# Feed-forward gate and up projections rewritten as paired seven-product block multiplications, with the down projection in two halves and the tile pools resized

A Trainium2 kernel in Tile, reviewed for correctness before it was run.

## The reference

~~~python
import jax, jax.numpy as jnp
from jax import lax
import numpy as np
D_MODEL = 1024
BATCH = 1
SEQ = 512
DEPTH = 2
RET_HEADS = 4
RET_DK = 128
RET_DV = 256
RET_QK = RET_HEADS * RET_DK
RET_V = RET_HEADS * RET_DV
RET_CHUNK = 128
ROPE_BASE = 10000.0
SB_HEADS = 8
SB_DH = 64
SB_W = SB_HEADS * SB_DH
SB_BLOCK = 128
FF = ((8 * D_MODEL + 3 * 256 - 1) // (3 * 256)) * 256
NORM_EPS = 1e-6
IN_SPLITS = (RET_QK, RET_QK, RET_V, RET_V, SB_W, SB_W, SB_W, D_MODEL, D_MODEL)
IN_COLS = sum(IN_SPLITS)
kernel_name = "hybrid_retention_stickbreaking_gated"
def _rmsnorm(x, g):
    x32 = x.astype(jnp.float32)
    y = x32 * lax.rsqrt(jnp.mean(x32 * x32, axis=-1, keepdims=True) + NORM_EPS)
    return (y * g.astype(jnp.float32)).astype(x.dtype)
def _split_cols(p):
    offs = np.cumsum(IN_SPLITS)[:-1].tolist()
    return jnp.split(p, offs, axis=-1)
def _rope(x):
    S, d = x.shape[1], x.shape[-1]
    half = d // 2
    pos = jnp.arange(S, dtype=jnp.float32)
    inv = 1.0 / (ROPE_BASE ** (jnp.arange(half, dtype=jnp.float32) / half))
    ang = pos[:, None] * inv[None, :]
    cos = jnp.cos(ang)[None, :, None, :]
    sin = jnp.sin(ang)[None, :, None, :]
    x32 = x.astype(jnp.float32)
    x1, x2 = x32[..., :half], x32[..., half:]
    return jnp.concatenate([x1 * cos - x2 * sin, x1 * sin + x2 * cos], axis=-1)
def _retention_chunkwise(q, k, v):
    B, S, H, DK = q.shape
    DV = v.shape[-1]
    C = RET_CHUNK
    N = S // C
    log_g = jnp.log1p(-jnp.exp2(-5.0 - jnp.arange(H, dtype=jnp.float32)))
    q = q.reshape(B, N, C, H, DK)
    k = k.reshape(B, N, C, H, DK)
    v = v.reshape(B, N, C, H, DV)
    i = jnp.arange(C, dtype=jnp.float32)
    diff = i[:, None] - i[None, :]
    dec = jnp.where(diff[None] >= 0,
                    jnp.exp(log_g[:, None, None] * jnp.maximum(diff, 0.0)[None]), 0.0)
    scores = jnp.einsum('bnihd,bnjhd->bnhij', q, k) * dec[None, None]
    o_intra = jnp.einsum('bnhij,bnjhe->bnihe', scores, v)
    k_dec = jnp.exp(log_g[:, None] * (C - 1.0 - i)[None, :])
    kv = jnp.einsum('bnjhd,hj,bnjhe->nbhde', k, k_dec, v)
    chunk_dec = jnp.exp(log_g * C)[None, :, None, None]
    def step(R, kv_n):
        return chunk_dec * R + kv_n, R
    _, R_prev = lax.scan(step, jnp.zeros((B, H, DK, DV), jnp.float32), kv)
    q_dec = jnp.exp(log_g[:, None] * (i + 1.0)[None, :])
    o_cross = jnp.einsum('bnihd,nbhde,hi->bnihe', q, R_prev, q_dec)
    return (o_intra + o_cross).reshape(B, S, H, DV)
def _head_norm(y):
    mu = jnp.mean(y, axis=-1, keepdims=True)
    var = jnp.mean(jnp.square(y - mu), axis=-1, keepdims=True)
    return (y - mu) * lax.rsqrt(var + NORM_EPS)
def _stick_breaking(q, k, v):
    B, S, H, d = q.shape
    scale = d ** -0.5
    outs = []
    for blk in range(S // SB_BLOCK):
        start, end = blk * SB_BLOCK, (blk + 1) * SB_BLOCK
        qb = q[:, start:end]
        kk = k[:, :end]
        vv = v[:, :end]
        z = jnp.einsum('bqhd,bkhd->bhqk', qb, kk).astype(jnp.float32) * scale
        q_pos = start + jnp.arange(SB_BLOCK)
        k_pos = jnp.arange(end)
        mask = (k_pos[None, :] < q_pos[:, None])[None, None]
        log_beta = jax.nn.log_sigmoid(z)
        log_one_minus = jnp.where(mask, jax.nn.log_sigmoid(-z), 0.0)
        suffix = lax.cumsum(log_one_minus, axis=3, reverse=True) - log_one_minus
        A = jnp.where(mask, jnp.exp(log_beta + suffix), 0.0)
        outs.append(jnp.einsum('bhqk,bkhd->bqhd', A.astype(v.dtype), vv))
    return jnp.concatenate(outs, axis=1)
def _mixer(h, w_in, w_ret_o, w_sb_o, w_out):
    B, S, _ = h.shape
    proj = jnp.einsum('bsd,df->bsf', h, w_in)
    rq, rk, rv, rg, sq, sk, sv, gr, gs = _split_cols(proj)
    rq = _rope(rq.reshape(B, S, RET_HEADS, RET_DK))
    rk = _rope(rk.reshape(B, S, RET_HEADS, RET_DK)) * (RET_DK ** -0.5)
    rv = rv.reshape(B, S, RET_HEADS, RET_DV).astype(jnp.float32)
    ret = _head_norm(_retention_chunkwise(rq, rk, rv)).reshape(B, S, RET_V).astype(h.dtype)
    ret = ret * jax.nn.silu(rg)
    ret = jnp.einsum('bsv,vd->bsd', ret, w_ret_o)
    sb = _stick_breaking(sq.reshape(B, S, SB_HEADS, SB_DH),
                         sk.reshape(B, S, SB_HEADS, SB_DH),
                         sv.reshape(B, S, SB_HEADS, SB_DH)).reshape(B, S, SB_W)
    sb = jnp.einsum('bsv,vd->bsd', sb, w_sb_o)
    merged = jax.nn.sigmoid(gr) * ret + jax.nn.sigmoid(gs) * sb
    return jnp.einsum('bsd,de->bse', merged, w_out)
def _swiglu(h, w_gate_up, w_down):
    gu = jnp.einsum('bsd,df->bsf', h, w_gate_up)
    g, u = gu[..., :FF], gu[..., FF:]
    return jnp.einsum('bsf,fd->bsd', jax.nn.silu(g) * u, w_down)
def setup_inputs(seed: int = 0) -> dict:
    key = jax.random.key(seed)
    ks = jax.random.split(key, 10)
    f32 = jnp.float32
    def w(k, shape, fan_in):
        return jax.random.normal(k, shape, f32) * (fan_in ** -0.5)
    return {
        "x": jax.random.normal(ks[0], (BATCH, SEQ, D_MODEL), f32),
        "norm_mix": 1.0 + 0.02 * jax.random.normal(ks[1], (DEPTH, D_MODEL), f32),
        "w_in": w(ks[2], (DEPTH, D_MODEL, IN_COLS), D_MODEL),
        "w_ret_o": w(ks[3], (DEPTH, RET_V, D_MODEL), RET_V),
        "w_sb_o": w(ks[4], (DEPTH, SB_W, D_MODEL), SB_W),
        "w_out": w(ks[5], (DEPTH, D_MODEL, D_MODEL), D_MODEL),
        "norm_ffn": 1.0 + 0.02 * jax.random.normal(ks[6], (DEPTH, D_MODEL), f32),
        "w_gate_up": w(ks[7], (DEPTH, D_MODEL, 2 * FF), D_MODEL),
        "w_down": w(ks[8], (DEPTH, FF, D_MODEL), FF),
        "norm_final": 1.0 + 0.02 * jax.random.normal(ks[9], (D_MODEL,), f32),
    }
def reference(x, norm_mix, w_in, w_ret_o, w_sb_o, w_out, norm_ffn, w_gate_up, w_down, norm_final):
    h = x
    for layer in range(DEPTH):
        hn = _rmsnorm(h, norm_mix[layer])
        h = h + _mixer(hn, w_in[layer], w_ret_o[layer], w_sb_o[layer], w_out[layer])
        hn = _rmsnorm(h, norm_ffn[layer])
        h = h + _swiglu(hn, w_gate_up[layer], w_down[layer])
    return _rmsnorm(h, norm_final)
_drawn_inputs = setup_inputs
def setup_inputs(seed=0):
    import zlib
    import numpy as np
    out = dict(_drawn_inputs(seed))
    spreads = {}
    factors = {'norm_ffn': 2.759, 'norm_final': 2.853}
    for name, (base, spread) in spreads.items():
        noise = np.random.default_rng([zlib.crc32(name.encode()), seed]).standard_normal(out[name].shape)
        drawn = base * np.exp(spread * noise) if base else spread * noise
        out[name] = __import__('jax').numpy.asarray(drawn.astype(out[name].dtype))
    for name, factor in factors.items():
        out[name] = (out[name] * factor).astype(out[name].dtype)
    return out
~~~

## The kernel before

This version passed the check below.

~~~python
from contextlib import ExitStack
import numpy as np
import concourse.bass as bass
import concourse.tile as tile
from concourse import mybir
from concourse._compat import with_exitstack
F32 = mybir.dt.float32
F32R = mybir.dt.float32r
I32 = mybir.dt.int32
BF16 = mybir.dt.bfloat16
AF = mybir.ActivationFunctionType
ALU = mybir.AluOpType
P = 128
D = 1024
T = 512
L = 2
KC = D // P
NT = T // P
RH, DK, DV = 4, 128, 256
SH, SD = 8, 64
FF = 2816
NF = FF // P
EPS = 1e-6
NEG = -1e30
ORDER = "S0 A0 B0 C0 S1 T0 U0+A1 V0+B1 C1 S2 T1 U1+A2 V1+B2 C2 S3 T2 U2+A3 V2+B3 C3 -0 T3 U3 V3"
WARM = 8
DOWN = [(0, 8), (8, 15), (15, 22)]
class Trunk:
    def __init__(self, ctx, tc):
        self.tc, self.nc = tc, tc.nc
        pool = lambda name, bufs, **k: ctx.enter_context(tc.tile_pool(name=name, bufs=bufs, **k))
        self.const = pool("const", 1)
        self.wp = pool("wp", 3)
        self.low = pool("low", 33)
        self.rawp = pool("rawp", 3)
        self.res = pool("res", 1)
        self.sm = pool("sm", 2)
        self.slots = pool("slots", 39)
        self.psg = pool("psg", 4, space=bass.MemoryType.PSUM)
        self.psa = pool("psa", 4, space=bass.MemoryType.PSUM)
    def unit(self, src, n=1024):
        nc = self.nc
        raw = self.rawp.tile([P, 1024], F32, name="raw", tag="raw")
        with self.tc.issue_after(self.last_load):
            nc.sync.dma_start(out=raw[:, :n], in_=src)
        hi = self.wp.tile([P, 1024], F32R, name="whi", tag="whi")
        self.last_hi = nc.scalar.activation(hi[:, :n], raw[:, :n], AF.Copy).ins
        lo = self.wp.tile([P, 1024], F32R, name="wlo", tag="wlo")
        nc.vector.tensor_tensor(out=lo[:, :n], in0=raw[:, :n], in1=hi[:, :n], op=ALU.subtract)
        return hi, lo
    def slot(self, name, dt=F32, low=False):
        return (self.low if low else self.slots).tile([P, T], dt, name=name, tag="low" if low else "slot")
    def bank(self):
        return self.psg.tile([P, T], F32, name="g", tag="g")
    def abank(self):
        return self.psa.tile([P, T], F32, name="a", tag="a")
    def mm3(self, out, ah, al, bh, bl, start, stop):
        mm = self.nc.tensor.matmul
        mm(out, lhsT=ah, rhs=bh, start=start, stop=False)
        mm(out, lhsT=ah, rhs=bl, start=False, stop=False)
        self.last_mm = mm(out, lhsT=al, rhs=bh, start=False, stop=stop).ins
    def feature_tile(self, src, xs, ps=None, first=True, last=True, off=0):
        n = len(xs)
        hi, lo = self.unit(src, n * P) if not isinstance(src, tuple) else src
        if ps is None:
            ps = self.bank()
        for c, (xh, xl) in enumerate(xs):
            s = slice(off + c * P, off + (c + 1) * P)
            self.mm3(ps, hi[:, s], lo[:, s], xh, xl, first and c == 0, last and c == n - 1)
        return ps
    def token_tiles(self, srcs, xs, beside):
        ps = [self.bank() for _ in range(NT)]
        for u, src in enumerate(srcs):
            hi, lo = self.unit(src)
            for t in range(NT):
                for c in range(2):
                    xh, xl = xs[2 * u + c]
                    ts, s = slice(t * P, (t + 1) * P), slice(c * T, (c + 1) * T)
                    first, last = u == 0 and c == 0, u == KC // 2 - 1 and c == 1
                    self.mm3_swapped(ps[t], xh[:, ts], xl[:, ts], hi[:, s], lo[:, s], first, last)
            if u < len(srcs) - 1:
                beside()
        return ps
    def mm3_swapped(self, out, ah, al, bh, bl, start, stop):
        mm = self.nc.tensor.matmul
        mm(out, lhsT=ah, rhs=bh, start=start, stop=False)
        mm(out, lhsT=al, rhs=bh, start=False, stop=False)
        mm(out, lhsT=ah, rhs=bl, start=False, stop=stop)
    def rsqrt(self, v, new, on_act=False):
        nc = self.nc
        a, y = new("rs_a"), new("rs_y")
        yi = y.bitcast(I32)
        nc.vector.tensor_single_scalar(out=yi, in_=v.bitcast(I32), scalar=1, op=ALU.logical_shift_right)
        nc.vector.tensor_scalar(out=yi, in0=yi, scalar1=-1, scalar2=0x5F3759DF, op0=ALU.mult, op1=ALU.add)
        for _ in range(3):
            if on_act:
                nc.scalar.activation(a, y, AF.Square)
            else:
                nc.vector.tensor_tensor(out=a, in0=y, in1=y, op=ALU.mult)
            nc.vector.scalar_tensor_tensor(out=a, in0=a, scalar=-0.5, in1=v, op0=ALU.mult, op1=ALU.mult)
            nc.vector.scalar_tensor_tensor(out=y, in0=a, scalar=1.5, in1=y, op0=ALU.add, op1=ALU.mult)
        return y
    def rms_rows(self, acc, width, on_act=True):
        ps = self.abank()
        for i, part in enumerate(self.split(acc, "acc")):
            self.nc.tensor.matmul(ps, lhsT=self.onesr, rhs=part, start=i == 0, stop=i == 1)
        v = self.slot("rs_v")
        self.nc.vector.tensor_scalar(out=v, in0=ps, scalar1=1.0 / width, scalar2=EPS, op0=ALU.mult, op1=ALU.add)
        return self.rsqrt(v, self.slot, on_act)
    def rms_tokens(self, accs, width, ts=range(NT)):
        n = len(ts)
        ps = self.bank()
        for j, t in enumerate(ts):
            for i, acc in enumerate(accs):
                self.nc.tensor.matmul(ps[:, j : j + 1], lhsT=acc[:, t * P : (t + 1) * P], rhs=self.ones[:, 0:1], start=i == 0, stop=i == len(accs) - 1)
        nc, new = self.nc, lambda name: self.sm.tile([P, NT], F32, name=name, tag=name)[:, :n]
        v, r, a, y = new("rs_v"), new("rs_r"), new("rs_a"), new("rs_y")
        nc.scalar.activation(r, ps[:, :n], AF.Sqrt, bias=self.eps, scale=1.0 / width)
        nc.vector.tensor_scalar(out=v, in0=ps[:, :n], scalar1=1.0 / width, scalar2=EPS, op0=ALU.mult, op1=ALU.add)
        nc.vector.reciprocal(y, r)
        nc.vector.tensor_tensor(out=a, in0=y, in1=y, op=ALU.mult)
        nc.vector.scalar_tensor_tensor(out=a, in0=a, scalar=-0.5, in1=v, op0=ALU.mult, op1=ALU.mult)
        nc.vector.scalar_tensor_tensor(out=y, in0=a, scalar=1.5, in1=y, op0=ALU.add, op1=ALU.mult)
        return y
    def start_norm(self, which):
        self.norm_col = which
        self.acc = None
        self.xs = []
    def feed(self, c, square=True, keep=lambda ins: ins):
        nc, x, g = self.nc, self.x[c], self.norms[:, self.norm_col * KC + c : self.norm_col * KC + c + 1]
        xh = self.slot("xh", F32R, True)
        self.last_feed = keep(nc.scalar.activation(xh, x, AF.Copy, scale=g)).ins
        xl = self.slot("xl", F32R, True)
        keep(nc.vector.scalar_tensor_tensor(out=xl, in0=x, scalar=g, in1=xh, op0=ALU.mult, op1=ALU.subtract))
        self.xs.append((xh, xl))
        if square:
            self.square(c)
    def load_start(self, xT, norms, wq):
        nc, keep = self.nc, self.tc.keep_in_program_order
        keep(nc.scalar.preload_act_table_set("natural_log_exp_and_others"))
        z, ps = self.sm.tile([P, T], BF16, name="zeros", tag="zeros", bufs=1), self.abank()
        nc.vector.memset(z, 0.0)
        for _ in range(WARM):
            nc.tensor.matmul(ps, lhsT=z[:, :P], rhs=z, start=True, stop=True)
        def load(t, src):
            self.last_load = keep(nc.sync.dma_start(out=t, in_=src)).ins
        def part(c, lo, hi):
            raw, (h, l), s = raws[c], self.first[c], slice(lo, hi)
            load(raw[:, s], wq[c][:, s])
            keep(nc.scalar.activation(h[:, s], raw[:, s], AF.Copy))
            keep(nc.vector.tensor_tensor(out=l[:, s], in0=raw[:, s], in1=h[:, s], op=ALU.subtract))
        self.first = [(self.slot("whi", F32R), self.slot("wlo", F32R)) for _ in range(KC)]
        raws = [self.slot("raw") for _ in range(KC)]
        self.start_norm(0)
        nc.scalar.dma_start(out=self.norms, in_=norms)
        part(0, 0, P)
        for c in range(KC):
            load(self.x[c], xT[c * P : (c + 1) * P, :])
            self.feed(c, square=False, keep=keep)
            if c == 0:
                part(0, P, T)
            if c < KC - 1:
                part(c + 1, 0, T)
        with self.tc.issue_after(self.last_feed):
            for c in range(KC):
                self.square(c)
    def first_tiles(self):
        ps = [self.bank() for _ in range(4)]
        for c, ((xh, xl), (hi, lo)) in enumerate(zip(self.xs, self.first)):
            for i in range(4):
                s = slice(i * P, (i + 1) * P)
                self.mm3(ps[i], hi[:, s], lo[:, s], xh, xl, c == 0, c == KC - 1)
        return ps
    def square(self, c):
        nc, x = self.nc, self.x[c]
        if self.acc is None:
            self.acc = self.sm.tile([P, T], F32, name="acc", tag="acc", bufs=1)
            nc.scalar.activation(self.acc, x, AF.Square)
        else:
            sq = self.sm.tile([P, T], F32, name="sq", tag="sq", bufs=2) if self.norm_col else self.slot("sq")
            self.last_square = nc.scalar.activation(sq, x, AF.Square).ins
            nc.gpsimd.tensor_tensor(out=self.acc, in0=self.acc, in1=sq, op=ALU.add)
    def split(self, src, name, low=False):
        nc = self.nc
        h, l = self.slot(name + "_h", F32R, low), self.slot(name + "_l", F32R, low)
        nc.scalar.activation(h, src, AF.Copy)
        nc.vector.tensor_tensor(out=l, in0=src, in1=h, op=ALU.subtract)
        return h, l
    def mixer(self, wf, wt, wsb, wro, wout, tabs, dec):
        nc, xs, slot = self.nc, self.xs, self.slot
        keys = []
        if self.first:
            first, banks = [], self.first_tiles()
            units = [self.unit(wf[12 + i]) for i in range(2)]
            with self.tc.issue_after(self.last_hi), self.tc.issue_after(self.last_square):
                for ps in banks:
                    first.append(slot("sq"))
                    copy = nc.scalar.activation(first[-1], ps, AF.Copy).ins
            keys = [self.feature_tile(units[0], xs)]
            with self.tc.issue_after(copy), self.tc.issue_after(self.last_mm):
                rb = self.rms_rows(self.acc, D, on_act=False)
            keys.append(self.feature_tile(units[1], xs))
        else:
            first = [self.feature_tile(wf[8], xs)]
            rb = self.rms_rows(self.acc, D)
        def scaled(u, name, ps=None):
            ps = ps or self.feature_tile(wf[u], xs)
            t = slot(name)
            self.last_scaled = nc.vector.tensor_tensor(out=t, in0=ps, in1=rb, op=ALU.mult).ins
            return t
        s_q, s_k = [], []
        def queries():
            for i in range(4):
                ps = first[i] if i < len(first) else self.feature_tile(wf[8 + i], xs)
                t = ps if self.first else slot("sq")
                nc.vector.scalar_tensor_tensor(out=t, in0=ps, scalar=SD**-0.5, in1=rb, op0=ALU.mult, op1=ALU.mult)
                s_q.append(t)
        if not self.first:
            queries()
        for i in range(4):
            s_k.append(scaled(12 + i, "sk", keys[i] if i < len(keys) else None))
        if self.first:
            with self.tc.issue_after(self.last_scaled):
                queries()
        self.first = None
        s_v = []
        cosr, sinr = slot("cosr"), slot("sinr")
        for i, t in enumerate((cosr, sinr)):
            nc.scalar.dma_start(out=t, in_=tabs[i])
            nc.vector.tensor_tensor(out=t, in0=t, in1=rb, op=ALU.mult)
        qk = {}
        def rope(which, pr):
            u = which * 4 + pr * 2
            a = self.feature_tile(wf[u], xs)
            beside()
            b = self.feature_tile(wf[u + 1], xs)
            t = [slot("rt") for _ in range(4)]
            for ti, (s, tab) in zip(t, ((a, cosr), (b, sinr), (a, sinr), (b, cosr))):
                nc.vector.tensor_tensor(out=ti, in0=s, in1=tab, op=ALU.mult)
            for j in range(2):
                dst, s = slot("qk"), slice(64 * j, 64 * j + 64)
                nc.vector.tensor_tensor(out=dst[0:64, :], in0=t[0][s, :], in1=t[1][s, :], op=ALU.subtract)
                nc.vector.tensor_tensor(out=dst[64:128, :], in0=t[2][s, :], in1=t[3][s, :], op=ALU.add)
                qk[which, 2 * pr + j] = dst
            beside()
        vc = {}
        def values(half):
            ps = self.token_tiles([wt[half * 4 + i] for i in range(4)], xs, beside)
            for t in range(NT):
                v, (h, l) = slot("v"), (slot("vc_h", F32R, True), slot("vc_l", F32R, True))
                vc[t, half] = h, l
                for j in range(2):
                    c = slice(j * DV, (j + 1) * DV)
                    s = self.sm.tile([P, 1], F32, name="vs", tag="vs")
                    nc.scalar.activation(v[:, c], ps[t][:, c], AF.Copy, scale=ytok[:, t : t + 1], accum_out=s)
                    m = self.sm.tile([P, 1], F32, name="vm", tag="vm")
                    nc.vector.tensor_single_scalar(out=m, in_=s, scalar=-1.0 / DV, op=ALU.mult)
                    nc.scalar.activation(h[:, c], v[:, c], AF.Identity, bias=m)
                    nc.vector.scalar_tensor_tensor(out=l[:, c], in0=v[:, c], scalar=m, in1=h[:, c], op0=ALU.add, op1=ALU.subtract)
        sbx = []
        if self.norm_col:
            self.tc.keep_in_program_order(nc.scalar.preload_act_table_set("natural_log_exp_and_others"))
        ops = {}
        def stacked(pr):
            q, k = s_q[pr], s_k[pr]
            ops[pr] = []
            for j in range(2):
                m, o = slice(64 * j, 64 * j + 64), slice(64 - 64 * j, 128 - 64 * j)
                qq, kk, kl = slot("qq", F32R), slot("kk", F32R), slot("kl", F32R)
                nc.scalar.activation(kk[m, :], k[m, :], AF.Copy)
                nc.scalar.activation(qq[m, :], q[m, :], AF.Copy)
                nc.vector.tensor_tensor(out=qq[o, :], in0=q[m, :], in1=qq[m, :], op=ALU.subtract)
                nc.scalar.activation(kk[o, :], k[m, :], AF.Copy)
                for r in (m, o):
                    nc.vector.tensor_tensor(out=kl[r, :], in0=k[m, :], in1=kk[m, :], op=ALU.subtract)
                ops[pr].append((qq, kk, kl))
        at, cx = {}, {}
        def stick_weights(pr, kind):
            for j in range(2):
                parts = {"A": [(3, 0)], "B": [(2, 0)], "C": [(1, 0), (0, 256)]}[kind]
                n = T if kind == "A" else T - P
                zb = self.abank()
                z = zb[:, :n]
                qq, kk, kl = ops[pr][j]
                for i, o in parts:
                    w, qs = (i + 1) * P, slice(i * P, (i + 1) * P)
                    u = max(w, 2 * P)
                    nc.tensor.matmul(zb[:, o : o + u], lhsT=qq[:, qs], rhs=kk[:, :u], start=True, stop=False, skip_group_check=True)
                    nc.tensor.matmul(zb[:, o : o + u], lhsT=qq[:, qs], rhs=kl[:, :u], start=False, stop=True, skip_group_check=True)
                    cx[pr, j, i] = (kind, j, o)
                w, s = slot("w")[:, :n], slot("z")[:, :n]
                nc.scalar.activation(w, z, AF.Abs)
                nc.scalar.activation(w, w, AF.Exp, scale=-1.0)
                nc.scalar.activation(w, w, AF.Ln, bias=1.0)
                nc.vector.scalar_tensor_tensor(out=w, in0=z, scalar=0.0, in1=w, op0=ALU.max, op1=ALU.add)
                for i, o in parts:
                    e = o + (i + 1) * P
                    keep = self.keep[:, T - (i + 1) * P :]
                    nc.vector.tensor_tensor_scan(out=s[:, o:e][:, ::-1], data0=keep[:, ::-1], data1=w[:, o:e][:, ::-1], initial=NEG, op0=ALU.mult, op1=ALU.subtract)
                nc.vector.tensor_tensor(out=s, in0=z, in1=s, op=ALU.add)
                self.last_exp = nc.scalar.activation(s, s, AF.Exp).ins
                at[pr, kind, j] = s
        place = {}
        def stick_turn(pr, second):
            groups = [("M", [(0, 2, 0), (1, 2, 256)]), ("L0", [(0, 1, 0), (0, 3, 384)]), ("L1", [(1, 1, 0), (1, 3, 384)]), ("K0", [(0, 0, 0)]), ("K1", [(1, 0, 0)])]
            for name, parts in groups[3:] if second else groups[:3]:
                ps, t = self.abank(), slot("at")
                for j, kb, o in parts:
                    for i in range(kb, NT):
                        kind, _, zo = cx[pr, j, i]
                        nc.tensor.transpose(out=ps[:, o + (i - kb) * P : o + (i - kb + 1) * P], in_=at[pr, kind, j][:, zo + kb * P : zo + (kb + 1) * P], identity=self.ident)
                    place[pr, j, kb] = t[:, o : o + (NT - kb) * P]
                if name[0] == "K":
                    nc.vector.tensor_copy(t, ps)
                else:
                    nc.scalar.activation(t, ps, AF.Copy)
        def stick_values(pr):
            o = self.abank()
            for kb in range(NT):
                for j in range(2):
                    h = 2 * pr + j
                    nc.tensor.matmul(o[64 * j : 64 * j + 64, kb * P :], lhsT=s_v[kb][:, h * SD : (h + 1) * SD], rhs=place[pr, j, kb], start=kb == 0, stop=kb == NT - 1)
            sbx.append(self.split(o, "sb"))
        ro, sqs = {}, []
        parts, ret = {}, {}
        def retention_split(h):
            parts[h] = [self.split(qk[i, h], "rqk") for i in range(2)]
        def retention_weights(h):
            q, k = qk[0, h], qk[1, h]
            (qh, ql), (kh, kl) = parts[h]
            at = ret[h] = []
            for j in range(NT):
                n, o = T - j * P, 0 if j < NT - 1 else P
                ps, ks = self.abank()[:, :n], slice(j * P, (j + 1) * P)
                if o:
                    nc.tensor.matmul(ps, lhsT=k[:, ks], rhs=q[:, j * P :], start=True, stop=True)
                else:
                    self.mm3(ps, kh[:, ks], kl[:, ks], qh[:, j * P :], ql[:, j * P :], True, True)
                a, ah, al = slot("sc"), slot("sc_h", F32R), slot("sc_l", F32R)
                nc.vector.tensor_tensor(out=a[:, o : o + n], in0=ps, in1=self.dec[h][:, :n], op=ALU.mult)
                if o:
                    nc.gpsimd.memset(a[:, :o], 0.0)
                ah, al, a = (t[:, : o + n] for t in (ah, al, a))
                nc.scalar.activation(ah, a, AF.Copy)
                nc.vector.tensor_tensor(out=al, in0=a, in1=ah, op=ALU.subtract)
                at.append((T - o - n, ah, al))
        def retention_values(h):
            sq2 = []
            for e in range(2):
                ps = self.abank()
                for j, (o, ah, al) in enumerate(ret[h]):
                    c = slice((h % 2) * DV + e * P, (h % 2) * DV + (e + 1) * P)
                    vh, vl = vc[j, h // 2]
                    self.mm3(ps[:, o:], vh[:, c], vl[:, c], ah, al, j == 0, j == NT - 1)
                o, s = slot("ro"), slot("rsq")
                nc.scalar.activation(o, ps, AF.Copy)
                nc.scalar.activation(s, ps, AF.Square)
                ro[2 * h + e] = o
                sq2.append(s)
            nc.gpsimd.tensor_tensor(out=sq2[0], in0=sq2[0], in1=sq2[1], op=ALU.add)
            sqs.append(sq2[0])
        def pieces():
            for steps in ORDER.split():
                for step in steps.split("+"):
                    kind, pr = step[0], int(step[1])
                    if kind == "S":
                        stacked(pr)
                    elif kind in "TU":
                        stick_turn(pr, kind == "U")
                    elif kind == "V":
                        stick_values(pr)
                    elif kind in "ABC":
                        stick_weights(pr, kind)
                yield
        ytok = self.sm.tile([P, NT], F32, name="ytok", tag="ytok")
        ps = self.abank()
        for t in range(NT):
            nc.tensor.transpose(out=ps[:, t * P : (t + 1) * P], in_=rb[:, t * P : (t + 1) * P], identity=self.ident)
        nc.vector.tensor_copy(ytok, ps[:, ::P])
        todo = pieces()
        beside = lambda: next(todo, None)
        ps = self.token_tiles([wt[8 + i] for i in range(4)], xs, beside)
        for t in range(NT):
            v = slot("sv")
            nc.scalar.activation(v, ps[t], AF.Copy, scale=ytok[:, t : t + 1])
            s_v.append(v)
        beside()
        for which in range(2):
            for pr in range(2):
                rope(which, pr)
        for half in range(2):
            values(half)
            beside()
        retention_split(0)
        self.dec = [slot("dec") for _ in range(RH)]
        for h in range(RH):
            nc.scalar.dma_start(out=self.dec[h], in_=dec[h])
        rg, rbh, retx = [], [], []
        def gate(j):
            s = slot("sig")
            with self.tc.issue_after(self.last_exp):
                nc.scalar.activation(s, rg[j], AF.Sigmoid)
            nc.vector.tensor_tensor(out=ro[j], in0=ro[j], in1=rg[j], op=ALU.mult)
            nc.vector.tensor_tensor(out=s, in0=s, in1=rbh[j // 2], op=ALU.mult)
            nc.vector.tensor_tensor(out=ro[j], in0=ro[j], in1=s, op=ALU.mult)
            retx.append(self.split(ro[j], "rt", True))
        for h in range(RH):
            rg.append(scaled(16 + 2 * h, "rg"))
            beside()
            retention_weights(h)
            if h:
                rbh.append(self.rms_rows(sqs[h - 1], DV))
            rg.append(scaled(17 + 2 * h, "rg"))
            beside()
            retention_values(h)
            if h < RH - 1:
                retention_split(h + 1)
        sbo = []
        def attention_out(i, us):
            t = scaled(32 + i, "gs")
            with self.tc.issue_after(self.last_exp):
                nc.scalar.activation(t, t, AF.Sigmoid)
            ps = self.feature_tile(us, sbx, off=(i % 2) * T)
            nc.vector.tensor_tensor(out=t, in0=ps, in1=t, op=ALU.mult)
            sbo.append(t)
        for i in range(8):
            if i % 2 == 0:
                us = self.unit(wsb[i // 2])
            attention_out(i, us)
            if i == 1:
                rbh.append(self.rms_rows(sqs[3], DV))
            gate(i)
        gr, mx = [], []
        for i in range(8):
            gr.append(scaled(24 + i, "gr"))
            nc.scalar.activation(gr[i], gr[i], AF.Sigmoid)
        for i in range(8):
            g = gr[i]
            ps = self.feature_tile(wro[i], retx)
            nc.vector.tensor_tensor(out=g, in0=ps, in1=g, op=ALU.mult)
            nc.vector.tensor_tensor(out=g, in0=g, in1=sbo[i], op=ALU.add)
            mx.append(self.split(g, "mx", True))
        for i in range(8):
            ps = self.feature_tile(wout[i], mx)
            nc.vector.tensor_tensor(out=self.x[i], in0=self.x[i], in1=ps, op=ALU.add)
            if i == 0:
                self.start_norm(self.norm_col + 1)
            self.feed(i)
    def ffn(self, wgu, wdn, last):
        nc, xs, slot = self.nc, self.xs, self.slot
        ax = []
        for f in range(NF):
            g = self.feature_tile(wgu[2 * f], xs)
            if f == 0:
                rb = self.rms_rows(self.acc, D)
            gs = slot("g")
            nc.vector.tensor_tensor(out=gs, in0=g, in1=rb, op=ALU.mult)
            nc.scalar.activation(gs, gs, AF.Silu)
            u = self.feature_tile(wgu[2 * f + 1], xs)
            us = slot("u")
            nc.vector.tensor_tensor(out=us, in0=u, in1=rb, op=ALU.mult)
            nc.vector.tensor_tensor(out=us, in0=us, in1=gs, op=ALU.mult)
            ax.append(self.split(us, "a", f < 8))
        if last:
            self.tc.keep_in_program_order(nc.scalar.preload_act_table_set("sqrt_and_others"))
        for i in range(KC - 1 if last else KC):
            ps = self.bank()
            for a, b in DOWN:
                self.feature_tile(wdn[i][:, a * P : b * P], ax[a:b], ps, a == 0, b == NF)
            nc.vector.tensor_tensor(out=self.x[i], in0=self.x[i], in1=ps, op=ALU.add)
            if i == 0:
                self.start_norm(self.norm_col + 1)
            if last:
                self.square(i)
                self.final_turn(i)
            else:
                self.feed(i)
        return ax
    def final_turn(self, c, lo=0, hi=T):
        nc = self.nc
        if c == 0:
            self.xt = [[self.slot("xt") for _ in range(2)] for _ in range(NT)]
        if c % 4 == 0:
            self.turned = [self.abank() for _ in range(NT)]
        xg = self.slot("xg")
        nc.scalar.activation(xg[:, lo:hi], self.x[c][:, lo:hi], AF.Copy, scale=self.norms[:, 4 * KC + c : 4 * KC + c + 1])
        for t in range(lo // P, hi // P):
            ps = self.turned[t]
            nc.tensor.transpose(out=ps[:, c % 4 * P : (c % 4 + 1) * P], in_=xg[:, t * P : (t + 1) * P], identity=self.ident)
            if c == 3:
                nc.vector.tensor_copy(self.xt[t][0], ps)
    def finish(self, wdn, ax, out):
        nc, c = self.nc, KC - 1
        units = [self.unit(wdn[c][:, a * P : b * P], (b - a) * P) for a, b in DOWN]
        for lo in (0, T // 2):
            hi = lo + T // 2
            ps = self.bank()[:, : T // 2]
            for (a, b), u in zip(DOWN, units):
                self.feature_tile(u, [(h[:, lo:hi], l[:, lo:hi]) for h, l in ax[a:b]], ps, a == 0, b == NF)
            x = self.x[c][:, lo:hi]
            nc.vector.tensor_tensor(out=x, in0=x, in1=ps, op=ALU.add)
            sq = self.slot("sq7")
            nc.scalar.activation(sq[:, lo:hi], x, AF.Square)
            self.final_turn(c, lo, hi)
            ts = range(lo // P, hi // P)
            y = self.rms_tokens([self.acc, sq], D, ts)
            for j, t in enumerate(ts):
                xt, rows = self.xt[t], slice(t * P, (t + 1) * P)
                nc.vector.tensor_scalar(out=xt[0], in0=xt[0], scalar1=y[:, j : j + 1], scalar2=None, op0=ALU.mult)
                nc.scalar.activation(xt[1], self.turned[t], AF.Copy, scale=y[:, j : j + 1])
                nc.sync.dma_start(out=out[rows, 0:T], in_=xt[0])
                nc.scalar.dma_start(out=out[rows, T:D], in_=xt[1])
    def run(self, xT, norms, tabs, dec, sqr, wq, wf, wt, wsb, wro, wout, wgu, wdn, out):
        nc = self.nc
        c = lambda shape, name, dt=F32: self.const.tile(shape, dt, name=name)
        self.norms = c([P, 5 * KC], "norms")
        self.x = [self.res.tile([P, T], F32, name=f"x{i}") for i in range(KC)]
        self.ident, self.ones = (c([P, P], n) for n in ("ident", "ones"))
        self.load_start(xT, norms, wq)
        for i, t in enumerate((self.ident, self.ones)):
            with self.tc.issue_after(self.last_load):
                nc.sync.dma_start(out=t, in_=sqr[i])
        self.onesr = c([P, P], "onesr", F32R)
        nc.vector.tensor_copy(self.onesr, self.ones)
        self.eps = c([P, 1], "eps")
        nc.gpsimd.memset(self.eps, EPS)
        self.keep = c([P, T], "keep", BF16)
        nc.gpsimd.memset(self.keep, 1.0)
        nc.gpsimd.affine_select(out=self.keep, in_=self.keep, pattern=[[-1, T]], base=T - P - 1, channel_multiplier=1, compare_op=ALU.not_equal, fill=0.0)
        for l in range(L):
            self.mixer(wf[l], wt[l], wsb[l], wro[l], wout[l], tabs, dec)
            ax = self.ffn(wgu[l], wdn[l], l == L - 1)
        self.finish(wdn[L - 1], ax, out)
@with_exitstack
def trunk(ctx, tc, *args):
    Trunk(ctx, tc).run(*args)
def _constants():
    half = DK // 2
    inv = np.float32(1.0) / (10000.0 ** (np.arange(half) / half)).astype(np.float32)
    ang = (inv[:, None] * np.arange(T, dtype=np.float32)[None, :]).astype(np.float64)
    tabs = np.stack([np.tile(f(ang), (2, 1)) for f in (np.cos, np.sin)])
    log_g = np.log1p(-np.exp2(-5.0 - np.arange(RH)))
    diff = np.arange(T)[None, :] - np.arange(P)[:, None]
    dec = np.exp(log_g[:, None, None] * np.maximum(diff, 0)[None]) * (diff >= 0)[None] * DK**-0.5
    sqr = np.stack([np.eye(P), np.ones((P, P))])
    return {k: np.ascontiguousarray(v.astype(np.float32)) for k, v in dict(tabs=tabs, dec=dec, sqr=sqr).items()}
def _columns(w, cols):
    k = w.shape[1] // P
    t = w[:, :, cols].reshape(L, k, P, -1, P)
    return np.ascontiguousarray(t.transpose(0, 3, 2, 1, 4)).reshape(L, -1, P, k * P)
def _rows(w, lo, n):
    t = w[:, :, lo : lo + n].reshape(L, KC // 2, 2, P, n // T, T)
    return np.ascontiguousarray(t.transpose(0, 4, 1, 3, 2, 5)).reshape(L, -1, P, 2 * T)
def kernel(**inputs):
    import concourse.bacc as bacc
    from concourse.bass_utils import run_bass_kernel_spmd
    a = {k: np.asarray(v) for k, v in inputs.items()}
    w_in, wgu = a["w_in"], a["w_gate_up"]
    rope = []
    for base in (0, RH * DK):
        for pr in range(2):
            for half in range(2):
                for h in (2 * pr, 2 * pr + 1):
                    rope += list(range(base + h * DK + half * 64, base + h * DK + half * 64 + 64))
    r = lambda lo, n: list(range(lo, lo + n))
    feat = rope + r(3072, 512) + r(3584, 512) + r(2048, 1024) + r(4608, 1024) + r(5632, 1024)
    gu = [c for f in range(NF) for base in (0, FF) for c in r(base + f * P, P)]
    norms = np.stack([a["norm_mix"][0], a["norm_ffn"][0], a["norm_mix"][1], a["norm_ffn"][1], a["norm_final"]])
    arrays = {
        "xT": np.ascontiguousarray(a["x"][0].T),
        "norms": np.ascontiguousarray(norms.reshape(5, KC, P).transpose(2, 0, 1)).reshape(P, 5 * KC),
        **_constants(),
        "wq": np.ascontiguousarray(w_in[0][:, 3072 : 3072 + T]).reshape(KC, P, T),
        "wf": _columns(w_in, feat),
        "wt": np.concatenate([_rows(w_in, 1024, 1024), _rows(w_in, 4096, 512)], 1),
        "wsb": np.ascontiguousarray(_columns(a["w_sb_o"], r(0, D)).reshape(L, 4, 2, P, T).transpose(0, 1, 3, 2, 4)).reshape(L, 4, P, 2 * T),
        "wro": _columns(a["w_ret_o"], r(0, D)),
        "wout": _columns(a["w_out"], r(0, D)),
        "wgu": _columns(wgu, gu),
        "wdn": _columns(a["w_down"], r(0, D)),
    }
    nc = bacc.Bacc("TRN2", target_bir_lowering=False, num_devices=1)
    args = [nc.dram_tensor(f"in_{k}", v.shape, F32, kind="ExternalInput").ap() for k, v in arrays.items()]
    args.append(nc.dram_tensor("out", (T, D), F32, kind="ExternalOutput").ap())
    with tile.TileContext(nc) as tc:
        trunk(tc, *args)
    res = run_bass_kernel_spmd(nc, [{f"in_{k}": v for k, v in arrays.items()}], core_ids=[0])
    return res.results[0]["out"][None]
~~~

## The change

The change cuts tensor-engine work in the feed-forward layer. For 17 of the 22 column blocks per layer, gate and up weights are taken as one 2x2 block matrix and multiplied by a 2x2 split of the normalised input with seven products instead of eight, Winograd's form of Strassen. Weight sums are prepared one block ahead by a generator, and the last two products and the activation of a block run behind the next block. The down projection is accumulated in two halves of 11 blocks, and the pools are resized for the new operands.

~~~diff
--- before.py
+++ after.py
@@ -23,20 +23,25 @@
 EPS = 1e-6
 NEG = -1e30
 ORDER = "S0 A0 B0 C0 S1 T0 U0+A1 V0+B1 C1 S2 T1 U1+A2 V1+B2 C2 S3 T2 U2+A3 V2+B3 C3 -0 T3 U3 V3"
 WARM = 8
-DOWN = [(0, 8), (8, 15), (15, 22)]
+PLAIN = 5
+HALF = NF // 2
+EARLY = 7
+XLOW = 17
+A_LOW = list(range(PLAIN, HALF)) + [18, 19, 20, 21]
+L_LOW = [0, 1, 2] + A_LOW
 class Trunk:
     def __init__(self, ctx, tc):
         self.tc, self.nc = tc, tc.nc
         pool = lambda name, bufs, **k: ctx.enter_context(tc.tile_pool(name=name, bufs=bufs, **k))
         self.const = pool("const", 1)
-        self.wp = pool("wp", 3)
+        self.wp = pool("wp", 2)
         self.low = pool("low", 33)
-        self.rawp = pool("rawp", 3)
+        self.rawp = pool("rawp", 2)
         self.res = pool("res", 1)
         self.sm = pool("sm", 2)
-        self.slots = pool("slots", 39)
+        self.slots = pool("slots", 41)
         self.psg = pool("psg", 4, space=bass.MemoryType.PSUM)
         self.psa = pool("psa", 4, space=bass.MemoryType.PSUM)
     def unit(self, src, n=1024):
         nc = self.nc
@@ -445,38 +450,222 @@
             nc.vector.tensor_tensor(out=self.x[i], in0=self.x[i], in1=ps, op=ALU.add)
             if i == 0:
                 self.start_norm(self.norm_col + 1)
             self.feed(i)
+    def add(self, out, a, b, op=ALU.add):
+        return self.tc.keep_in_program_order(self.nc.vector.tensor_tensor(out=out, in0=a, in1=b, op=op))
+    def act(self, out, a, f=AF.Copy):
+        return self.tc.keep_in_program_order(self.nc.scalar.activation(out, a, f))
+    def sub(self, out, a, b):
+        return self.add(out, a, b, ALU.subtract)
+    def raw_unit(self, src):
+        raw = self.rawp.tile([P, 1024], F32, name="raw", tag="raw")
+        self.nc.sync.dma_start(out=raw, in_=src)
+        return raw
+    def pair_weights(self, gate, up):
+        a, b = self.raw_unit(gate), self.raw_unit(up)
+        p, q = slice(0, T), slice(T, 2 * T)
+        wide = lambda: (self.wp.tile([P, 1024], F32R, name="whi", tag="whi"), self.wp.tile([P, 1024], F32R, name="wlo", tag="wlo"))
+        one = lambda n: (self.slot(n + "h", F32R), self.slot(n + "l", F32R))
+        w = {}
+        ah, al = wide()
+        self.act(ah, a)
+        yield w
+        s1 = self.slot("s1")
+        self.add(s1, b[:, p], b[:, q])
+        self.sub(al, a, ah)
+        w["A11"], w["A12"] = ((ah[:, s], al[:, s]) for s in (p, q))
+        h, l = w["A22"] = one("a22")
+        self.act(h, b[:, q])
+        h1, l1 = w["S1"] = one("s1")
+        self.act(h1, s1)
+        self.sub(l, b[:, q], h)
+        self.sub(b[:, p], a[:, p], b[:, p])
+        self.sub(b[:, q], a[:, p], s1)
+        bh, bl = wide()
+        self.act(bh, b)
+        self.add(a[:, q], a[:, q], b[:, q])
+        self.sub(l1, s1, h1)
+        self.sub(bl, b, bh)
+        w["S3"], w["S2"] = ((bh[:, s], bl[:, s]) for s in (p, q))
+        yield
+        h, l = w["S4"] = one("s4")
+        self.act(h, a[:, q])
+        self.sub(l, a[:, q], h)
+        yield
+    def pair_input(self, c, rb):
+        nc, tt = self.nc, self.nc.vector.tensor_tensor
+        h = T // 2
+        p, q = slice(0, h), slice(h, T)
+        b1, b2, u, v = (self.slot(n) for n in ("xn", "xn", "xu", "xv"))
+        for t, k in ((b1, c), (b2, c + 4)):
+            nc.vector.scalar_tensor_tensor(out=t, in0=self.x[k], scalar=self.norms[:, self.norm_col * KC + k : self.norm_col * KC + k + 1], in1=rb, op0=ALU.mult, op1=ALU.mult)
+        tt(out=u[:, p], in0=b1[:, q], in1=b1[:, p], op=ALU.subtract)
+        tt(out=u[:, q], in0=b2[:, q], in1=b1[:, q], op=ALU.subtract)
+        tt(out=v[:, p], in0=u[:, p], in1=b2[:, q], op=ALU.subtract)
+        tt(out=v[:, q], in0=b2[:, p], in1=v[:, p], op=ALU.add)
+        low = lambda: self.xlow.pop() if self.xlow else False
+        if c % 2 == 0:
+            l = low()
+            self.b11 = self.slot("xb_h", F32R, l), self.slot("xb_l", F32R, l)
+        s = slice(c % 2 * h, c % 2 * h + h)
+        hi, lo = (t[:, s] for t in self.b11)
+        nc.scalar.activation(hi, b1[:, p], AF.Copy)
+        tt(out=lo, in0=b1[:, p], in1=hi, op=ALU.subtract)
+        self.xf["B11"].append((hi, lo))
+        for t, names in ((b2, ("B21", "B22")), (u, ("T1", "T3")), (v, ("T2", "T4"))):
+            hi, lo = self.split(t, "xf", low())
+            for name, s in zip(names, (p, q)):
+                self.xf[name].append((hi[:, s], lo[:, s]))
+    def block(self, out, w, x, start):
+        hi, lo = w
+        for c, (xh, xl) in enumerate(self.xf[x]):
+            s = slice(c * P, (c + 1) * P)
+            for k, (l, r) in enumerate(((hi, xh), (lo, xh), (hi, xl))):
+                mm = self.nc.tensor.matmul(out, lhsT=l[:, s], rhs=r, start=start and c == 0 and k == 0, stop=c == 3 and k == 2, skip_group_check=True)
+                if c == 0 and k == 0:
+                    self.tc.keep_in_program_order(mm)
+    def activated(self, u, g, keep=lambda ins: ins):
+        f = len(self.ax)
+        a, hi = self.slot("a", F32, f in A_LOW), self.slot("a_h", F32R, f >= PLAIN)
+        keep(self.nc.vector.tensor_tensor(out=a, in0=u, in1=g, op=ALU.mult))
+        keep(self.nc.scalar.activation(hi, a, AF.Copy))
+        self.ax.append((hi, a))
+    def low_part(self, f):
+        hi, a = self.ax[f]
+        lo = self.slot("a_l", F32R, f in L_LOW)
+        self.sub(lo, a, hi)
+        self.ax[f] = hi, lo
+    def turn(self, prep=None):
+        if self.old:
+            x, zy, t, w = self.old
+            u3 = self.slot("u3")
+            self.act(u3[:, : T // 2], x[:, : T // 2])
+        first = next(prep) if prep else None
+        if self.done:
+            self.activated(*self.done, keep=self.tc.keep_in_program_order)
+        if self.old:
+            self.add(x[:, T // 2 :], zy[:, T // 2 :], u3[:, : T // 2])
+        self.open, self.old, self.done = self.old or self.open, None, None
+        return first
+    def last_products(self):
+        x, zy, t, w = self.open
+        self.block(x[:, : T // 2], w["A22"], "T4", False)
+        yield
+        self.block(zy[:, T // 2 :], w["S4"], "B22", False)
+        self.add(t, zy, t)
+        self.act(t, t, AF.Silu)
+        self.done, self.open = (x, t), None
+        yield
+    def step(self, w, prep, other=lambda: None):
+        p, q = slice(0, T // 2), slice(T // 2, T)
+        nxt = self.turn(prep)
+        behind = self.last_products() if self.open else iter(())
+        x, zy, t = self.bank(), self.abank(), self.slot("pu")
+        self.block(x[:, p], w["A11"], "B11", True)
+        self.act(t[:, p], x[:, p])
+        self.block(zy[:, p], w["A12"], "B21", True)
+        if prep:
+            next(prep)
+        else:
+            other()
+        next(behind, None)
+        self.block(x[:, p], w["S2"], "T2", False)
+        self.act(t[:, q], x[:, p])
+        self.block(zy[:, q], w["S1"], "T1", True)
+        if prep:
+            next(prep)
+        next(behind, None)
+        self.block(x[:, p], w["S3"], "T3", False)
+        self.old = x, zy, t, w
+        return nxt
     def ffn(self, wgu, wdn, last):
         nc, xs, slot = self.nc, self.xs, self.slot
-        ax = []
-        for f in range(NF):
+        self.ax, self.xf, self.xlow = [], {n: [] for n in ("B11", "B21", "B22", "T1", "T2", "T3", "T4")}, XLOW * [True]
+        self.old = self.open = self.done = None
+        weights = lambda f: self.pair_weights(wgu[2 * f], wgu[2 * f + 1])
+        for f in range(PLAIN):
             g = self.feature_tile(wgu[2 * f], xs)
             if f == 0:
                 rb = self.rms_rows(self.acc, D)
+            if f == PLAIN - 1:
+                prep = weights(PLAIN)
+                w = next(prep)
             gs = slot("g")
             nc.vector.tensor_tensor(out=gs, in0=g, in1=rb, op=ALU.mult)
             nc.scalar.activation(gs, gs, AF.Silu)
             u = self.feature_tile(wgu[2 * f + 1], xs)
+            if f == PLAIN - 1:
+                next(prep), next(prep)
             us = slot("u")
             nc.vector.tensor_tensor(out=us, in0=u, in1=rb, op=ALU.mult)
-            nc.vector.tensor_tensor(out=us, in0=us, in1=gs, op=ALU.mult)
-            ax.append(self.split(us, "a", f < 8))
+            self.activated(us, gs)
+            if f < 4:
+                self.pair_input(f, rb)
+        for half in range(2):
+            def lows():
+                self.units = self.down_units(wdn, half, 0)
+                for k in range(EARLY):
+                    self.low_part(half * HALF + k)
+            end = (HALF, NF - 1)[half]
+            for f in range(PLAIN if half == 0 else HALF + 1, end):
+                w = self.step(w, weights(f + 1))
+            self.step(w, None, lows)
+            self.turn()
+            if half == 0:
+                w = self.down(wdn, 0, range(KC), lambda: weights(HALF + 1))
         if last:
             self.tc.keep_in_program_order(nc.scalar.preload_act_table_set("sqrt_and_others"))
-        for i in range(KC - 1 if last else KC):
+        self.down(wdn, 1, range(KC - 1 if last else KC), None, last)
+    def down_units(self, wdn, half, i):
+        f0 = half * HALF
+        return [(a, b, self.unit(wdn[i][:, a * P : b * P], (b - a) * P)) for a, b in ((f0, f0 + 6), (f0 + 6, f0 + HALF))]
+    def down(self, wdn, half, tiles, weights, last=False):
+        nc, f0 = self.nc, half * HALF
+        f1 = f0 + HALF
+        for i in tiles:
             ps = self.bank()
-            for a, b in DOWN:
-                self.feature_tile(wdn[i][:, a * P : b * P], ax[a:b], ps, a == 0, b == NF)
+            units = self.down_units(wdn, half, i) if i else self.units
+            if i == 0:
+                behind = self.last_products() if half else iter(())
+                mm, where = nc.tensor.matmul, {f: (u, slice((f - a) * P, (f - a + 1) * P)) for a, b, u in units for f in range(a, b)}
+                def high(f):
+                    u, s = where[f]
+                    for k in range(2):
+                        mm(ps, lhsT=u[k][:, s], rhs=self.ax[f][0], start=f == f0 and k == 0, stop=False)
+                def low(f):
+                    u, s = where[f]
+                    mm(ps, lhsT=u[0][:, s], rhs=self.ax[f][1], start=False, stop=f == f1 - 1)
+                for f in range(f0 + EARLY, f1 - 1):
+                    self.low_part(f)
+                for f in range(f0, f1 - 1):
+                    if f in (f0 + 4, f0 + 6):
+                        next(behind, None)
+                    high(f)
+                if half:
+                    self.activated(*self.done, keep=self.tc.keep_in_program_order)
+                    self.done = None
+                for f in range(f0, f1 - 1):
+                    low(f)
+                self.low_part(f1 - 1)
+                high(f1 - 1)
+                low(f1 - 1)
+            else:
+                if weights and i == tiles[-1]:
+                    prep = weights()
+                    w = next(prep)
+                    next(prep), next(prep)
+                for a, b, u in units:
+                    self.feature_tile(u, self.ax[a:b], ps, a == f0, b == f1)
             nc.vector.tensor_tensor(out=self.x[i], in0=self.x[i], in1=ps, op=ALU.add)
-            if i == 0:
+            if half and i == 0:
                 self.start_norm(self.norm_col + 1)
-            if last:
+            if half and last:
                 self.square(i)
                 self.final_turn(i)
-            else:
+            elif half:
                 self.feed(i)
-        return ax
+        return w if weights else None
     def final_turn(self, c, lo=0, hi=T):
         nc = self.nc
         if c == 0:
             self.xt = [[self.slot("xt") for _ in range(2)] for _ in range(NT)]
@@ -488,16 +677,16 @@
             ps = self.turned[t]
             nc.tensor.transpose(out=ps[:, c % 4 * P : (c % 4 + 1) * P], in_=xg[:, t * P : (t + 1) * P], identity=self.ident)
             if c == 3:
                 nc.vector.tensor_copy(self.xt[t][0], ps)
-    def finish(self, wdn, ax, out):
+    def finish(self, wdn, out):
         nc, c = self.nc, KC - 1
-        units = [self.unit(wdn[c][:, a * P : b * P], (b - a) * P) for a, b in DOWN]
+        units = self.down_units(wdn, 1, c)
         for lo in (0, T // 2):
             hi = lo + T // 2
             ps = self.bank()[:, : T // 2]
-            for (a, b), u in zip(DOWN, units):
-                self.feature_tile(u, [(h[:, lo:hi], l[:, lo:hi]) for h, l in ax[a:b]], ps, a == 0, b == NF)
+            for a, b, u in units:
+                self.feature_tile(u, [(h[:, lo:hi], l[:, lo:hi]) for h, l in self.ax[a:b]], ps, a == HALF, b == NF)
             x = self.x[c][:, lo:hi]
             nc.vector.tensor_tensor(out=x, in0=x, in1=ps, op=ALU.add)
             sq = self.slot("sq7")
             nc.scalar.activation(sq[:, lo:hi], x, AF.Square)
@@ -528,10 +717,10 @@
         nc.gpsimd.memset(self.keep, 1.0)
         nc.gpsimd.affine_select(out=self.keep, in_=self.keep, pattern=[[-1, T]], base=T - P - 1, channel_multiplier=1, compare_op=ALU.not_equal, fill=0.0)
         for l in range(L):
             self.mixer(wf[l], wt[l], wsb[l], wro[l], wout[l], tabs, dec)
-            ax = self.ffn(wgu[l], wdn[l], l == L - 1)
-        self.finish(wdn[L - 1], ax, out)
+            self.ffn(wgu[l], wdn[l], l == L - 1)
+        self.finish(wdn[L - 1], out)
 @with_exitstack
 def trunk(ctx, tc, *args):
     Trunk(ctx, tc).run(*args)
 def _constants():
~~~

## The check

The check is the build for the chip, then a run in the instruction-level simulator with its race detector on. The run must end, and the outputs must be finite and agree with the reference within bounds. The ways it can end:

A. it passes
B. a data race: two accesses to the same memory (SBUF, PSUM or DRAM) that nothing orders, a PSUM bank conflict among them
C. a semaphore race: a wait that different increments can meet, or an increment or clear that is not ordered with a wait and can change what the wait sees
D. deadlock or hang: instructions wait on each other for ever, whether the build finds the cycle, the simulator stops, or the run times out
E. NaN or inf turns up in an output or on the way
F. wrong values: finite, but they differ from the reference by more than the check allows
G. a read of memory that was never written or still holds another tile's data, or an access out of bounds
H. the build refuses the kernel: no space, an operand or instruction that the hardware rules do not allow, or a check of the builder such as low-precision accumulation
I. the chip stops the program with an error

## The review, before the run

**Algebra.** `pair_weights` leaves S3 = A11−A21 in `b[:, p]`, −S2 = A11−S1 in `b[:, q]`, and S4 = A12−S2 in `a[:, q]`. `pair_input` makes T1, T3, −T2 and −T4, so both sign flips cancel where they should. `t` ends as P1+P2 | U2+P5+P3, which is the gate. `x` ends as U3−P4 | U3+P5, which is the up. This is right.

**PSUM.** In `zy`, the second `start=True` (S1·T1) clears the bank's written-bits, but P2 is already complete and its data stay, as the Trainium skill's PSUM page states. S4·B22 then accumulates where the bits are set. VectorE's write to `x[:, T // 2 :]` changes no bits. Every VectorE instruction has at most one PSUM input. Same-bank accesses within a tile are serialised. Safe.

**Trip counts.** Half 0 steps f = 5..11 and the extra `turn()` activates f = 10. Half 1 steps 12..21 and `down` finishes 21. `self.ax` has each index before `low_part` reads it. Safe.

**Space.** The large pools now take about 188 KiB per partition, less than before. They fit.

**Low pool (33 tiles).** `XLOW` is 17, but each `low()` call covers a pair: `split` makes `_h` and `_l`, and `b11` is also two tiles. `pair_input` makes 4+3+4+3 = 14 calls, so the list never runs out and 28 tiles go to `low`.
- While `xs` still holds 16 low tiles, 28 more cannot fit. These splits could wait for the plain blocks to finish.
- The 28 tiles are read by every `block` up to f = 21, so only 5 low tiles remain.
- `activated` takes two low tiles per f from 5 to 10 (`f in A_LOW`, `f >= PLAIN`). f = 5 and 6 take four, and `a` of f = 7 takes the fifth.
- `a_h` of f = 7 finds none. An `a` is released only by `low_part`, called from `lows` in step 11, and there f = 0, 1, 2 need low tiles first (`L_LOW`).
- The blocked `a_h` write is kept in program order on ScalarE, so later kept copies such as `self.act(t[:, p], x[:, p])` cannot pass it. No later release can come.

**`wp` with two buffers.** In `step`, the second `next(prep)` issues `self.act(bh, b)` for f+1.
- The two `whi` slots then hold the next block's `ah` and the current `bh`.
- The current `bh` is released only after `self.block(x[:, p], w["S3"], "T3", False)`.
- That block must wait for `self.act(t[:, q], x[:, p])` to read U2.
- That copy is kept behind `act(bh, b)` on ScalarE. This closes a cycle, and a third buffer would open it.

**`rawp` with two buffers.** At f = 4, `w = next(prep)` loads raw `a` and `b` before the up projection's `unit` asks for a raw tile.
- `b` is freed only after `bh` and `bl` are written.
- `bh` comes after that unit's `whi` in tag order, and the unit's `whi` needs the raw tile.
- `a` is freed only in stage three, behind `act(bh, b)`. This is the earliest cycle in the code.
- Letting `bh` go first does not help. `ah` and `bh` would fill `whi` until A12·B21 runs. The later `xf` operands wait for `xs`, which waits for that same up projection.

**Other hazards.** Semaphores come from the framework. Ordinary reads, in-place updates of `raw`, and the halves of `t` follow tracked dependencies. Numerics keep three-term split products; the block sums lose little.

**Least trust.** The pool counts against the kept-order chains deserve the least trust: `XLOW`, `wp` = 2 and `rawp` = 2. Three separate counts end in a wait that nothing can satisfy, and the build's scheduler should find it.

A 4%, B 1%, C 1%, D 89%, E 0%, F 2%, G 1%, H 2%, I 0%

Forecast: D

## The result

The version deadlocked.

~~~text
DeadlockException: Deadlock detected!
Tile xf_l_4235 (needed by I-4237, InstTensorTensor from kernel.py::192) is waiting for a slot of tag 'low' of pool 'low' (bufs=33); all of that tag's slots are held by xb_h_4038, xb_h_4230, xb_l_4039, xb_l_4231, xf_h_4042, xf_h_4046, xf_h_4050, xf_h_4137, xf_h_4141, xf_h_4145, xf_h_4234, xf_l_4043, xf_l_4047, xf_l_4051, xf_l_4138, xf_l_4142, xf_l_4146, xh_3656, xh_3694, xh_3733, xh_3772, xh_3811, xh_3850, xh_3889, xh_3928, xl_3658, xl_3696, xl_3735, xl_3774, xl_3813, xl_3852, xl_3891, xl_3930.
Tile raw_4382 (needed by I-4383, InstDMACopy from kernel.py::50) is waiting for a slot of tag 'raw' (without tag= or offset=, a tile's tag is its name) of pool 'rawp' (bufs=2); all of that tag's slots are held by raw_4372, raw_4374.
If the tiles on a line above must be live at the same time, raise bufs= for their tag or give some of them another tag.
  line 774, in kernel: with tile.TileContext(nc) as tc:
~~~

## The repair

A later version passed the same check. Against the failing version:

~~~diff
--- before.py
+++ after.py
@@ -27,7 +27,7 @@
 PLAIN = 5
 HALF = NF // 2
 EARLY = 7
-XLOW = 17
+XLOW = 8
 A_LOW = list(range(PLAIN, HALF)) + [18, 19, 20, 21]
 L_LOW = [0, 1, 2] + A_LOW
 class Trunk:
@@ -35,12 +35,12 @@
         self.tc, self.nc = tc, tc.nc
         pool = lambda name, bufs, **k: ctx.enter_context(tc.tile_pool(name=name, bufs=bufs, **k))
         self.const = pool("const", 1)
-        self.wp = pool("wp", 2)
+        self.wp = pool("wp", 3)
         self.low = pool("low", 33)
-        self.rawp = pool("rawp", 2)
+        self.rawp = pool("rawp", 3)
         self.res = pool("res", 1)
         self.sm = pool("sm", 2)
-        self.slots = pool("slots", 41)
+        self.slots = pool("slots", 39)
         self.psg = pool("psg", 4, space=bass.MemoryType.PSUM)
         self.psa = pool("psa", 4, space=bass.MemoryType.PSUM)
     def unit(self, src, n=1024):
~~~

## Which parts matter

Each of these was run through the same check:

- only the part of the repair at lines 30 to 30 (from `XLOW = 17`) of the failing version: deadlocked ("DeadlockException: Deadlock detected! / Tile raw_4382 (needed by I-4383, InstDMACopy from kernel.py::50) is waiting for a slot of tag 'raw' (without tag= or offset=, a tile's tag is its name) of pool 'rawp' (bufs=2); all of that tag's slots are held by raw_4372, raw_4374. / If the tiles on a line above must be live at the same time, raise bufs= for their tag or give some of them another tag.")
- only the part of the repair at lines 38 to 43 (from `self.wp = pool("wp", 2)`) of the failing version: deadlocked ("DeadlockException: Deadlock detected! / Tile raw_5043 (needed by I-5044, InstDMACopy from kernel.py::462) is waiting for a slot of tag 'raw' (without tag= or offset=, a tile's tag is its name) of pool 'rawp' (bufs=3); all of that tag's slots are held by raw_4914, raw_4916, raw_5041. / Tile a_h_4922 (needed by I-4924, InstActivation from kernel.py::531) is waiting for a slot of tag 'low' of pool 'low' (bufs=33); all of that tag's slots are held by a_4667, a_4794, a_4921, a_h_4668, a_h_4795, xb_h_4038, xb_h_4230, xb_l_4039, xb_l_4231, xf_h_4042, xf_h_4046,")

## Why

**The raw cycle.** `self.rawp = pool("rawp", 2)` gives two raw slots. In the `f == PLAIN - 1` trip, code order is as follows.

1. `w = next(prep)` runs `a, b = self.raw_unit(gate), self.raw_unit(up)` and writes `ah`. These are the holders, raw_4372 and raw_4374.
2. `u = self.feature_tile(wgu[2 * f + 1], xs)` calls `unit`, whose load at line 50 first writes raw_4382. This is the waiter.
3. `next(prep), next(prep)` contains the last readers of the holders: `self.act(bh, b)`, `self.sub(bl, b, bh)`, `self.act(h, a[:, q])` and `self.sub(l, a[:, q], h)`.

The waiter therefore stands between the holders' first writes and their last reads. It needs a holder released. The release of `b` needs `bh`, a `whi` tile that comes after the up unit's own `whi` in tag order. That `whi` is written from raw_4382. The release of `a` comes in the last stage, kept behind `self.act(bh, b)`. The ring closes.

**The low line.** `low` has 33 slots, and `xs` holds 16 of them until the f = 4 up tile has read them. Each `low()` call that returns True covers two tiles. `pair_input(0)` takes 8, `pair_input(1)` takes 6, and `pair_input(2)` takes `xb_h`, `xb_l` and one `xf_h`. That is 17, and 16 + 17 = 33. The next tile, xf_l_4235, waits. Here that wait is secondary: the last readers of `xs` sit behind raw_4382. The pools-only run gets past it.

**The second deadlock.** With `XLOW = 17` there are 14 `low()` calls, so 28 low tiles stay live through the block products. Five slots remain. Block 5 is opened in step 6 and activated in step 7's `turn`, so f = 7 is activated in step 9's `turn`. By then `a` and `a_h` of f = 5 and 6, and `a` of f = 7, fill all five. The waiter a_h_4922 follows these holders. An `a` is released only by `low_part`, first reached through `lows` in step 11. The pools-only run names exactly these five tiles. Its raw_5043 line follows from this. raw_4914 and raw_4916 were loaded just before a_h_4922, and their remaining readers are kept behind its activation.

**The repair.** The runs of parts show that neither half suffices.

- `XLOW = 8` alone removes the low line, since 16 + 16 = 32 fits. The raw_4382 line remains.
- The pool lines alone clear raw_4382 and then stop at a_h_4922.
- Together they pass. With 16 block-input tiles in `low`, 17 slots remain. The `a` and `a_h` of f = 5 to 10 need 12, which leaves room for `low_part` to start releasing.

This is a cure: live tiles now fit their slots.

**Not settled.** `wp`, `rawp` and `slots` were never run apart. From the code, raw_4382 needs the third `rawp` buffer whatever `wp` is (not run). With two `wp` buffers, a cycle inside `step` also follows from the code: `act(bh, b)` waits for the S3 block, the S3 block waits for `self.act(t[:, q], x[:, p])`, and that copy is kept behind `act(bh, b)` (not run). `slots` from 41 to 39 cures no wait shown. It probably pays for the added buffers: 41 slots would bring the pools to about 210 KiB, against the roughly 208 KiB usable per partition that the Trainium skill's SBUF page gives (not run).

## On a chip

The fault stops the build: `DeadlockException` is raised on leaving `with tile.TileContext(nc) as tc:`, so no program exists that a chip could run. The objection is nonetheless real, because with these slot counts, and with the tag order and the kept order of this code, no order of the instructions satisfies the waits. This rests on the tool message and the code; nothing was run on a chip.

## The review in hindsight

The review was right, and the step that decided it was placing first writes and last reads of the two raw tiles around the f = 4 up projection. It said of `rawp` that "This is the earliest cycle in the code", and the run with only `XLOW` changed stops at that very tile.

Its low-pool count also held. It noted that the splits "could wait for the plain blocks to finish", so it did not take the early low shortage for the fatal one. It then found that "`a_h` of f = 7 finds none", which the pools-only run reports as a_h_4922.

Of its "Three separate counts", the runs show two. The `wp` cycle follows from the code as written, but every run shown either stops before `step` or already has three buffers.

## What to carry to other kernels

When a change cuts a pool's buffers while a generator loads tiles early, write down each tile's first write and last read in code order. A request for the same tag between them needs its own slot if the later reads depend on that request. Count tiles, not calls: one flag here covered a high and a low tile, and 14 calls became 28 live tiles. After clearing one deadlock, recount the later loops, since the build reported the second only once the first was gone.
